# Encoder layer: bidirectional gated linear attention, differential attention, gated feed-forward

A Trainium2 kernel in Tile, and a series of changes to it. Each change is traced through the code, then its result is given.

Weights stream from DRAM through `raw` into `whi` and `wlo` pairs; TensorE forms three-term products while `pump()` advances generators in `side` that do head work and regrouping between matmuls. The mixing stage uses `mixp` and `work`; after `drain()`, the last `w_out` products and `mixctx.close()`, the pool `ffn` takes over those bytes beside `const`, `wpool`, `big` and `small`. The feed-forward part runs in two phases, each with up products per 512-column chunk and then down products over pairs of 512-column output chunks, using seven products in place of eight at the steps in `S_UP` and `S_DOWN`; Tile derives all waits from the recorded tile accesses. The shapes in use are `NK` = 16, `NH` = 8, `DEPTH` = 1, 292 columns of `params`, and six chunks in the longer phase, so `nkp` = 24. The Trainium skill's page "SBUF — State Buffer" gives 224 KiB per partition less 16 KiB of DMA scratch, which is about 208 KiB, and tiles are padded to 32 bytes per partition.

## The inputs

The reference program's inputs, by name, type and shape:

~~~text
x: float32 [1, 256, 2048]
norm_mix_w: float32 [1, 2048]
w_in: float32 [1, 2048, 8192]
hg_lb_logits: float32 [2, 1, 1024]
hg_onorm_w: float32 [1, 128]
da_qnorm_w: float32 [1, 64]
da_knorm_w: float32 [1, 64]
da_lambda: float32 [1, 4, 64]
da_subln_w: float32 [1, 128]
w_out: float32 [1, 2048, 2048]
norm_ffn_w: float32 [1, 2048]
w_gate: float32 [1, 2048, 5632]
w_up: float32 [1, 2048, 5632]
w_down: float32 [1, 5632, 2048]
~~~

## The kernel

This version passes the check below.

~~~python
import math
from collections import deque
from contextlib import ExitStack
import numpy as np
import concourse.bass as bass
import concourse.tile as tile
from concourse import mybir
from concourse.masks import make_identity
from concourse._compat import with_exitstack
F32 = mybir.dt.float32
F32R = mybir.dt.float32r
BF16 = mybir.dt.bfloat16
U8 = mybir.dt.uint8
AF = mybir.ActivationFunctionType
ALU = mybir.AluOpType
AX = mybir.AxisListType
PSUM = bass.MemoryType.PSUM
P = 128
SEQ = 256
TT = SEQ // P
NC = 512
HPC = NC // P
KG = 4
DH = 64
Q = 32
NQ = P // Q
EPS = 1e-6
WARMUP, X_AT = 13, 30
X_CUTS = [2, 2]
KU = 2
RAW_BUFS, HL_BUFS, HAT_BUFS = 5, 3, 5
HL_MORE = 2
PHASES = 2
S_UP = (2, 4)
S_DOWN = ((1, 3, 5, 7), (1, 3, 5))
EVERY_IN, EVERY_OUT, EVERY_FFN, WIDTH = 1, 1, 2, 2
LB_FLOOR = 1e-30
LB_CEIL = 1.0 - 1e-6
LEVELS = [1, 2, 4, 8, 16, 32, 64]
LAM_INIT = 0.8 - 0.6 * math.exp(-0.3 * 0)
def sub_ap(t, off, dims):
    a = t[:] if not isinstance(t, bass.AP) else t
    return bass.AP(a.tensor, a.offset + off, [list(a.ap[0])] + [list(d) for d in dims])
@with_exitstack
def encoder_layer(ctx: ExitStack, tc: tile.TileContext, xT, xr, w_in, w_out, w_gate, w_up, w_down,
                  nmix_w, params,
                  dist, masks, out):
    nc = tc.nc
    NK = xT.shape[1]
    D = NK * P
    NCH_IN = w_in.shape[0]
    G = NCH_IN // 8
    NH = G * HPC
    NCH_D = w_out.shape[0]
    NF = w_gate.shape[0]
    NKF = NF * HPC
    NKG = NK // KG
    DEPTH = (params.shape[1] - NK - 4 - 4 * DH) // (2 * NH)
    const = ctx.enter_context(tc.tile_pool(name="const", bufs=1))
    wpool = ctx.enter_context(tc.tile_pool(name="wpool", bufs=4))
    big = ctx.enter_context(tc.tile_pool(name="big", bufs=1))
    small = ctx.enter_context(tc.tile_pool(name="small", bufs=4))
    mixctx = ctx.enter_context(ExitStack())
    mixp = mixctx.enter_context(tc.tile_pool(name="mixp", bufs=1))
    work = mixctx.enter_context(tc.tile_pool(name="work", bufs=2))
    dram = ctx.enter_context(tc.tile_pool(name="dram", bufs=4, space=bass.MemoryType.DRAM))
    ps_mm = ctx.enter_context(tc.tile_pool(name="ps_mm", bufs=3, space=PSUM))
    ps_tp = ctx.enter_context(tc.tile_pool(name="ps_tp", bufs=2, space=PSUM))
    ps_sc = ctx.enter_context(tc.tile_pool(name="ps_sc", bufs=3, space=PSUM))
    class Stream:
        def __init__(self, srcs, items):
            self.srcs, self.items, self.raw, self.parts = srcs, items, {}, {}
            self.nl = self.ns = self.at = self.nx = 0
            self.more = None
        def cuts(self, u):
            return [slice(k, k + 1) for k in range(KU)] if u == 0 else [slice(0, KU)]
        def load(self, upto):
            while self.nl <= min(upto, len(self.srcs) - 1):
                raw = wpool.tile([P, KU, NC], F32, tag="raw", name="raw", bufs=RAW_BUFS)
                for k in self.cuts(self.nl):
                    self.last_load = nc.sync.dma_start(out=raw[:, k, :], in_=self.srcs[self.nl][:, k, :])
                self.raw[self.nl] = raw
                self.nl += 1
        def hl_tiles(self):
            pool, n = wpool, ""
            if self.more is not None:
                if self.nx % (HL_BUFS + HL_MORE) % 2 and self.nx % (HL_BUFS + HL_MORE) < 2 * HL_MORE:
                    pool, n = self.more, "2"
                self.nx += 1
            return (pool.tile([P, KU, NC], F32R, tag=t + n, name=t, bufs=HL_MORE if n else HL_BUFS)
                    for t in ("whi", "wlo"))
        def split(self, upto):
            while self.ns <= min(upto, len(self.items) - 1):
                kind, *us = self.items[self.ns]
                self.load(max(us))
                hi, lo = self.hl_tiles()
                with tc.high_priority():
                    tt = nc.vector.tensor_tensor
                    if kind == "unit":
                        raw, cuts = self.raw[us[0]], self.cuts(us[0])
                    elif kind == "last":
                        raw, cuts = self.raw[us[0]], [slice(1, 2)]
                    else:
                        r1, r2 = (self.raw[u] for u in us)
                        if kind == "first sums":
                            raw, cuts = r2, [slice(0, KU)]
                            tt(out=r2[:, 1, :], in0=r2[:, 1, :], in1=r2[:, 0, :], op=ALU.subtract)
                            tt(out=r2[:, 0, :], in0=r2[:, 0, :], in1=r1[:, 0, :], op=ALU.subtract)
                        else:
                            raw, cuts = r1, [slice(0, KU)]
                            tt(out=r1[:, 0, :], in0=r2[:, 1, :], in1=r1[:, 0, :], op=ALU.add)
                            tt(out=r1[:, 1, :], in0=r1[:, 1, :], in1=r1[:, 0, :], op=ALU.subtract)
                    for k in cuts:
                        nc.scalar.copy(out=hi[:, k, :], in_=raw[:, k, :])
                        self.last_split = tt(out=lo[:, k, :], in0=raw[:, k, :], in1=hi[:, k, :].bitcast(F32),
                                             op=ALU.subtract)
                self.parts[self.ns] = (hi, lo)
                self.ns += 1
        def next(self):
            i = self.at
            self.at += 1
            ahead = HL_BUFS - 2 + (HL_MORE if self.more is not None else 0)
            j = min(i + ahead, len(self.items) - 1)
            if self.items[i][0] == "unit" and self.more is None:
                self.load(self.items[j][1] + RAW_BUFS)
            self.split(j)
            if self.more is not None:
                nxt = self.items[j + 1:j + 4]
                self.load(min([min(it[1:]) for it in nxt], default=len(self.srcs)) + RAW_BUFS - 1)
            return self.parts.pop(i)
    def halves(src):
        return [src[:, i * KU:(i + 1) * KU, :] for i in range(KG // KU)]
    nmw = const.tile([P, NK], F32, name="nmw")
    nc.scalar.dma_start(out=nmw, in_=nmix_w)
    h_hi = big.tile([P, NK, SEQ], F32R, tag="hhi", name="h_hi")
    h_lo = big.tile([P, NK, SEQ], F32R, tag="hlo", name="h_lo")
    xsb = big.tile([P, TT, D], F32, tag="x", name="xsb")
    order = []
    for g in range(G):
        order += [(1, g), (2, g), (0, g), (3, g), (4, g), (5, g), (6, g), (7, g)]
    KO1 = list(range(0, 2 * NH - HPC))
    KO2 = list(range(2 * NH - HPC, 2 * NH))
    srcs = []
    for kind, g in order:
        for kg in range(NKG):
            srcs += halves(w_in[kind * G + g, kg])
    for c in range(NCH_D):
        for kg in range(len(KO1) // KG):
            srcs += halves(w_out[c, kg])
    for c in range(NCH_D):
        srcs += halves(w_out[c, len(KO1) // KG])
    items = [("unit", u) for u in range(len(srcs))]
    def pair_plan(pick, n, s):
        steps = []
        def unit(c, i):
            srcs.append(pick(c, i))
            return len(srcs) - 1
        for i in range(max(s) + 1):
            if i in s:
                u, v = unit(0, i), unit(1, i)
                items.extend((("unit", u), ("last", v), ("first sums", u, v), ("second sums", u, v)))
                steps.append(("seven", i))
            else:
                for c in range(2):
                    items.append(("unit", unit(c, i)))
                    steps.append(("plain", i, c))
        for c in range(2):
            for i in range(max(s) + 1, n):
                items.append(("unit", unit(c, i)))
                steps.append(("plain", i, c))
        return steps
    def half(src, i):
        return halves(src[i // 2])[i % 2]
    phases, up_plan, down_plan = [], {}, {}
    for ph in range(PHASES):
        f0, f1 = -(-NF * ph // PHASES), -(-NF * (ph + 1) // PHASES)
        phases.append(range(f0, f1))
        for f in phases[ph]:
            up_plan[f] = pair_plan(lambda c, i: half((w_gate, w_up)[c][f], i), NK // 2, S_UP)
        for cp in range(NCH_D // 2):
            down_plan[ph, cp] = pair_plan(lambda c, i: half(w_down[2 * cp + c], 2 * f0 + i),
                                          2 * (f1 - f0), S_DOWN[ph])
    stream = Stream(srcs, items)
    warm = work.tile([P, NC], BF16, tag="junk", name="warm", bufs=1)
    nc.vector.memset(warm, 0.0)
    wps = ps_tp.tile([P, NC], F32, tag="tp", name="wps")
    for _ in range(WARMUP):
        nc.tensor.matmul(out=wps, lhsT=warm[:, :P], rhs=warm, start=True, stop=True)
    def split_x(xt, k0, n):
        for k in range(n):
            kk = k0 + k
            nc.scalar.activation(out=h_hi[:, kk, :], in_=xt[:, kk % KG, :], func=AF.Copy, scale=nmw[:, kk:kk + 1])
            nc.vector.scalar_tensor_tensor(out=h_lo[:, kk, :], in0=xt[:, kk % KG, :], scalar=nmw[:, kk:kk + 1],
                                           in1=h_hi[:, kk, :].bitcast(F32), op0=ALU.mult, op1=ALU.subtract)
    k0 = 0
    for n in X_CUTS + [KG] * (NKG - 1):
        if k0 % KG == 0:
            xt = work.tile([P, KG, SEQ], F32, tag="zs", name="xt", bufs=2)
        nc.sync.dma_start(out=xt[:, k0 % KG:k0 % KG + n, :], in_=xT[:, k0:k0 + n, :])
        k0 += n
        upto = min(-(-k0 // KU) - 1, RAW_BUFS - 1)
        stream.load(upto)
        split_x(xt, k0 - n, n)
        if upto < HL_BUFS:
            stream.split(upto)
    ident = const.tile([P, P], F32, name="ident")
    make_identity(nc, ident)
    nhalf = const.tile([P, 8], F32, name="nhalf")
    nc.gpsimd.memset(nhalf, -0.5)
    dist_sb = const.tile([P, TT, SEQ], F32, name="dist_sb")
    masks_sb = const.tile([P, len(LEVELS), P], U8, name="masks_sb")
    vec = const.tile([P, params.shape[1]], F32, name="vec")
    nfw = vec[:, 0:NK]
    onw, qnw, kn1, slw = (vec[:, NK + i:NK + i + 1] for i in range(4))
    nlb = 2 * NH * DEPTH
    lbx = vec[:, NK + 4:NK + 4 + nlb].rearrange("p (a h l) -> p a h l", a=2, l=DEPTH)
    lq4 = vec[:, NK + 4 + nlb:].rearrange("p (a b d) -> p a b d", a=2, b=2)
    knw = const.tile([P, 2], F32, name="knw")
    lprod = const.tile([P, 2, DH], F32, name="lprod")
    lsum = const.tile([P, 2], F32, name="lsum")
    lexp = const.tile([P, 2], F32, name="lexp")
    lamv = const.tile([P, TT, 2], F32, name="lamv")
    lbm = const.tile([P, 2, NH], F32, name="lbm")
    lb = const.tile([P, 2, NH], F32, name="lb")
    lbf = const.tile([P, 2, NH], F32, name="lbf")
    oml = const.tile([P, 2, NH], F32, name="oml")
    lbd = const.tile([P, 2, NH], F32, name="lbd")
    ssq1 = const.tile([P, TT, NCH_D], F32, name="ssq1")
    rstd1 = const.tile([P, TT], F32, name="rstd1")
    def rsqrt_mean(ss, n, cols, name):
        v = small.tile([P, cols], F32, tag=f"v{cols}", name=name + "_v")
        nc.vector.tensor_scalar(out=v, in0=ss, scalar1=1.0 / n, scalar2=EPS, op0=ALU.mult, op1=ALU.add)
        r = small.tile([P, cols], F32, tag=f"r{cols}", name=name)
        nc.gpsimd.tensor_tensor(out=r, in0=v, in1=nhalf[:, :cols], op=ALU.pow)
        return r
    def token_rstd(ssq, r):
        tot = small.tile([P, TT], F32, tag="tot", name="tot")
        nc.vector.tensor_reduce(out=tot, in_=ssq, axis=AX.X, op=ALU.add)
        nc.vector.tensor_scalar(out=tot, in0=tot, scalar1=1.0 / D, scalar2=EPS, op0=ALU.mult, op1=ALU.add)
        nc.gpsimd.tensor_tensor(out=r, in0=tot, in1=nhalf[:, :TT], op=ALU.pow)
    def later(out, in_):
        with tc.issue_after(stream.last_load.ins):
            nc.sync.dma_start(out=out, in_=in_)
    def setup():
        for _ in range(X_AT):
            yield
        for c in range(NCH_D):
            cs = slice(c * NC, (c + 1) * NC)
            later(xsb[:, :, cs], xr[:, :, cs])
            for tt in range(TT):
                junk = work.tile([P, NC], F32, tag="junk", name="junk", bufs=1)
                nc.scalar.activation(out=junk, in_=xsb[:, tt, cs], func=AF.Square, accum_out=ssq1[:, tt, c:c + 1])
            yield
            yield
        token_rstd(ssq1, rstd1)
        kept["rstd1"] = True
        yield
        later(vec, params)
        later(dist_sb, dist)
        yield
        masks_f = work.tile([P, len(LEVELS), P], F32, tag="pk", name="masks_f")
        later(masks_f, masks)
        nc.gpsimd.tensor_copy(out=masks_sb, in_=masks_f)
        yield
        nc.vector.memset(knw, 0.0)
        for m in range(2):
            nc.vector.tensor_copy(out=knw[m * DH:(m + 1) * DH, m:m + 1], in_=kn1[m * DH:(m + 1) * DH, :])
        nc.vector.tensor_scalar(out=qnw, in0=qnw, scalar1=DH ** -0.5, scalar2=None, op0=ALU.mult)
        nc.vector.tensor_scalar(out=slw, in0=slw, scalar1=1.0 - LAM_INIT, scalar2=None, op0=ALU.mult)
        nc.vector.tensor_tensor(out=lprod, in0=lq4[:, :, 0, :], in1=lq4[:, :, 1, :], op=ALU.mult)
        nc.vector.tensor_reduce(out=lsum, in_=lprod, axis=AX.X, op=ALU.add)
        nc.scalar.activation(out=lexp, in_=lsum, func=AF.Exp)
        nc.vector.memset(lamv, 1.0)
        for tt in range(TT):
            nc.vector.tensor_tensor(out=lamv[:, tt, 1:2], in0=lexp[:, 1:2], in1=lexp[:, 0:1], op=ALU.subtract)
            nc.vector.tensor_scalar(out=lamv[:, tt, 1:2], in0=lamv[:, tt, 1:2], scalar1=LAM_INIT, scalar2=None,
                                    op0=ALU.subtract)
        yield
        over_depth = lbm.unsqueeze(3).broadcast_to([P, 2, NH, DEPTH])
        nc.vector.tensor_reduce(out=lbm, in_=lbx, axis=AX.X, op=ALU.max)
        nc.vector.tensor_tensor(out=lbx, in0=lbx, in1=over_depth, op=ALU.subtract)
        nc.scalar.activation(out=lbx, in_=lbx, func=AF.Exp)
        nc.vector.tensor_reduce(out=lbm, in_=lbx, axis=AX.X, op=ALU.add)
        nc.vector.reciprocal(out=lbm, in_=lbm)
        nc.vector.tensor_tensor(out=lbx, in0=lbx, in1=over_depth, op=ALU.mult)
        nc.vector.tensor_tensor(out=lb, in0=lbx[:, :, :, 0], in1=lbx[:, :, :, 0], op=ALU.subtract)
        nc.vector.tensor_scalar(out=lb, in0=lb, scalar1=0.0, scalar2=LB_CEIL, op0=ALU.max, op1=ALU.min)
        nc.vector.tensor_scalar(out=lbf, in0=lb, scalar1=LB_FLOOR, scalar2=None, op0=ALU.max)
        nc.vector.tensor_scalar(out=oml, in0=lb, scalar1=-1.0, scalar2=1.0, op0=ALU.mult, op1=ALU.add)
        nc.vector.tensor_tensor(out=lbd, in0=lb, in1=lbf, op=ALU.subtract)
        yield
    kept = {}
    side = deque([setup()])
    turn = [0]
    def pump():
        while side:
            i = turn[0] % min(WIDTH, len(side))
            turn[0] = i + 1
            try:
                next(side[i])
                return
            except StopIteration:
                del side[i]
                turn[0] = i
    def drain():
        while side:
            pump()
    def product(a_hi, a_lo, ks, accs, every):
        nu = len(ks) // KU
        slot = 0
        for i in range(nu):
            whi, wlo = stream.next()
            for tt in range(TT):
                acc = accs[tt]
                for k in range(KU):
                    kk = ks[i * KU + k]
                    hi = a_hi[:, kk, tt * P:(tt + 1) * P]
                    lo = a_lo[:, kk, tt * P:(tt + 1) * P]
                    first = i == 0 and k == 0
                    last = i == nu - 1 and k == KU - 1
                    nc.tensor.matmul(out=acc, lhsT=hi, rhs=whi[:, k, :], start=first, stop=False)
                    nc.tensor.matmul(out=acc, lhsT=hi, rhs=wlo[:, k, :], start=False, stop=False)
                    nc.tensor.matmul(out=acc, lhsT=lo, rhs=whi[:, k, :], start=False, stop=last)
                    slot += 1
                    if every and slot % every == 0:
                        pump()
    def new_accs(other=False):
        pool, tag = (ps_sc, "sc") if other else (ps_mm, "mm")
        return [pool.tile([P, NC], F32, tag=tag, name="acc") for _ in range(TT)]
    m_hi = mixp.tile([P, 2 * NH, SEQ], F32R, name="m_hi")
    m_lo = mixp.tile([P, 2 * NH, SEQ], F32R, name="m_lo")
    def settle(n):
        u = stream.at
        for _ in range(2 * HPC * n):
            yield
            if stream.at >= u + n:
                break
    def regroup(dst, src, tmp, far=3):
        for tt in range(TT):
            with tc.issue_after(stream.last_split.ins):
                nc.vector.transpose(out=tmp[:, :, :, tt, :],
                                    in_=src[:, tt, :].rearrange("p (k b c) -> p b k c", b=NQ, c=Q))
            yield
        via = dram.tile([P, NQ, HPC * TT * Q], F32, tag="via", name="via")
        for q in range(NQ):
            later(via[:, q, :].rearrange("(b c) r -> c b r", c=Q),
                  tmp[q * Q:(q + 1) * Q].rearrange("c b k t i -> c b (k t i)"))
        yield from settle(2)
        later(dst.rearrange("p q k t i -> p (q k t i)"), via.rearrange("p q r -> p (q r)"))
        yield from settle(far)
    def put_mixed(src, head, w):
        tp = ps_tp.tile([P, NC], F32, tag="tp", name="tpo")
        for tt in range(TT):
            nc.tensor.transpose(out=tp[:, tt * P:(tt + 1) * P], in_=src[:, tt, :], identity=ident)
        nc.scalar.activation(out=m_hi[:, head, :], in_=tp[:, :SEQ], func=AF.Copy, scale=w)
        nc.vector.scalar_tensor_tensor(out=m_lo[:, head, :], in0=tp[:, :SEQ], scalar=w,
                                       in1=m_hi[:, head, :].bitcast(F32), op0=ALU.mult, op1=ALU.subtract)
    def head_of(z, hl):
        return z[:, :, hl, :, :].rearrange("p q t i -> p t q i")
    def quarters(a):
        return a.rearrange("p (t q i) -> p t q i", q=NQ, i=Q)
    def gla_head(g, hl):
        while not all((kind, g) in kept for kind in (0, 1, 2)):
            yield
        zf, zb, zq = kept[1, g], kept[2, g], kept[0, g]
        head = g * HPC + hl
        cs = slice(hl * P, (hl + 1) * P)
        pk = work.tile([P, 4, SEQ], F32, tag="pk", name="pk")
        tt6 = work.tile([P, 6, SEQ], F32, tag="six", name="t6")
        t1 = tt6[:, 0:3, :]
        t2 = tt6[:, 3:6, :]
        ks = work.tile([P, SEQ], F32, tag="ks", name="ks")
        st = work.tile([P, TT, SEQ], F32, tag="st", name="st")
        for d, z in enumerate((zf, zb)):
            with tc.issue_after(stream.last_split.ins):
                nc.scalar.activation(out=quarters(t1[:, d, :]), in_=head_of(z, hl), func=AF.Sigmoid)
                nc.scalar.activation(out=quarters(pk[:, 2 + d, :]), in_=head_of(z, hl), func=AF.Sigmoid, scale=-1.0)
        yield
        for d in range(2):
            nc.scalar.activation(out=t1[:, d, :], in_=t1[:, d, :], func=AF.Identity, scale=oml[:, d, head:head + 1],
                                 bias=lbf[:, d, head:head + 1])
            nc.scalar.activation(out=pk[:, 2 + d, :], in_=pk[:, 2 + d, :], func=AF.Identity,
                                 scale=oml[:, d, head:head + 1], bias=lbd[:, d, head:head + 1])
        nc.gpsimd.tensor_copy(out=t1[:, 2, :], in_=t1[:, 0, :])
        yield
        nc.vector.tensor_tensor(out=ks, in0=pk[:, 2, :], in1=pk[:, 3, :], op=ALU.add)
        for d in range(2):
            nc.vector.tensor_tensor(out=quarters(pk[:, d, :]), in0=head_of(zq, hl), in1=quarters(t1[:, 1 + d, :]),
                                    op=ALU.mult)
        yield
        stf = st.rearrange("p j t -> p (j t)")
        sdiag = sub_ap(st, 0, [[SEQ + P, TT], [1, P]])
        tot = {"t": t1, "base": 0, "n": SEQ, "next": 0}
        def operands(m):
            hat = work.tile([P, 2, SEQ], F32, tag="hat", name="hat", bufs=HAT_BUFS)
            nb = SEQ // (2 * m)
            nc.scalar.copy(out=sub_ap(hat, 0, [[SEQ, 2], [2 * m, nb], [m, 2], [1, m]]),
                           in_=sub_ap(pk, 0, [[2 * SEQ, 2], [2 * m, nb], [SEQ + m, 2], [1, m]]))
            tcur, tbase, tn = tot["t"], tot["base"], tot["n"]
            for base, tb in ((2 * SEQ, 0), (0, tn)):
                ap = sub_ap(pk, base, [[2 * m, nb], [SEQ + m, 2], [1, m]])
                tap = sub_ap(tcur, tbase + tb + 1, [[2, nb], [tn - 1, 2], [0, m]])
                nc.vector.tensor_tensor(out=ap, in0=ap, in1=tap, op=ALU.mult)
            if m < LEVELS[-1]:
                nc.vector.tensor_tensor(out=sub_ap(t2, tot["next"], [[tn // 2, 3], [1, tn // 2]]),
                                        in0=sub_ap(tcur, tbase, [[tn, 3], [2, tn // 2]]),
                                        in1=sub_ap(tcur, tbase + 1, [[tn, 3], [2, tn // 2]]), op=ALU.mult)
                tot.update(t=t2, base=tot["next"], n=tn // 2)
                tot["next"] += 3 * (tn // 2)
            return hat
        def scores(sc, kk, qq):
            for j in range(TT):
                nc.tensor.matmul(out=sc[:, j, :], lhsT=kk[:, j * P:(j + 1) * P], rhs=qq(j), start=True, stop=True)
        def put(li, sc):
            nc.vector.copy_predicated(sdiag, masks_sb[:, li, :].unsqueeze(1).broadcast_to([P, TT, P]), sc)
        for pair in ((None, 0), (1, 2), (3, 4), (5, 6)):
            hats = [None if li is None else operands(LEVELS[li]) for li in pair]
            yield
            sc = ps_sc.tile([P, 2, TT, P], F32, tag="sc", name="sc")
            for i, hat in enumerate(hats):
                if hat is None:
                    scores(sc[:, i, :, :], ks, lambda j: zq[:, :, hl, j, :])
                else:
                    scores(sc[:, i, :, :], hat[:, 1, :], lambda j: hat[:, 0, j * P:(j + 1) * P])
            yield
            for i, li in enumerate(pair):
                if li is None:
                    nc.scalar.copy(out=sdiag, in_=sc[:, i, :, :])
                else:
                    put(li, sc[:, i, :, :])
            yield
        sc = ps_sc.tile([P, TT, P], F32, tag="sc", name="sc")
        nc.tensor.matmul(out=sc[:, 0, :], lhsT=pk[:, 2, 0:P], rhs=pk[:, 1, P:2 * P], start=True, stop=True)
        nc.tensor.matmul(out=sc[:, 1, :], lhsT=pk[:, 3, P:2 * P], rhs=pk[:, 0, 0:P], start=True, stop=True)
        nc.scalar.copy(out=stf[:, P:3 * P], in_=sc.rearrange("p j t -> p (j t)"))
        yield
        while (3, g) not in kept:
            yield
        v = kept[3, g]
        o = ps_sc.tile([P, TT, P], F32, tag="sc", name="og")
        for tt in range(TT):
            for j in range(TT):
                nc.tensor.matmul(out=o[:, tt, :], lhsT=st[:, j, tt * P:(tt + 1) * P], rhs=v[:, j, cs],
                                 start=j == 0, stop=j == TT - 1)
        yield
        ss = small.tile([P, TT], F32, tag="ss", name="ss")
        osb = work.tile([P, TT, P], F32, tag="osb", name="osb")
        for tt in range(TT):
            nc.scalar.activation(out=osb[:, tt, :], in_=o[:, tt, :], func=AF.Square, accum_out=ss[:, tt:tt + 1])
        r = rsqrt_mean(ss, P, TT, "rgla")
        yield
        while (4, g) not in kept:
            yield
        sg = kept[4, g]
        for tt in range(TT):
            nc.vector.scalar_tensor_tensor(out=osb[:, tt, :], in0=o[:, tt, :], scalar=r[:, tt:tt + 1],
                                           in1=sg[:, tt, cs], op0=ALU.mult, op1=ALU.mult)
        yield
        put_mixed(osb, head, onw[:, 0:1])
        yield
    def att_head(g, hl):
        while not all((kind, g) in kept for kind in (5, 6)):
            yield
        qn, kn = kept[5, g], kept[6, g]
        head = g * HPC + hl
        cs = slice(hl * P, (hl + 1) * P)
        qk = work.tile([P, 6, SEQ], F32R, tag="six", name="qk")
        zs = (head_of(qn, hl), head_of(kn, hl))
        ops = [(0, 1, 0, qnw[:, 0:1]), (2, 4, 1, knw[:, 0:1]), (3, 5, 1, knw[:, 1:2])]
        for hi, lo, i, w in ops:
            with tc.issue_after(stream.last_split.ins):
                nc.scalar.activation(out=quarters(qk[:, hi, :]), in_=zs[i], func=AF.Copy, scale=w)
        for hi, lo, i, w in ops:
            for tt in range(TT):
                ts = slice(tt * P, (tt + 1) * P)
                nc.vector.scalar_tensor_tensor(out=qk[:, lo, ts].rearrange("p (q i) -> p q i", i=Q), in0=zs[i][:, tt],
                                               scalar=w, in1=qk[:, hi, ts].bitcast(F32).rearrange("p (q i) -> p q i", i=Q),
                                               op0=ALU.mult, op1=ALU.subtract)
        yield
        st = work.tile([P, TT, SEQ], F32, tag="st", name="at")
        sums = small.tile([P, TT, 2], F32, tag="sums", name="sums")
        pr = work.tile([P, TT, 2, SEQ], F32, tag="pk", name="pr")
        for tt in range(TT):
            sc = ps_sc.tile([P, 2, SEQ], F32, tag="sc", name="sca")
            tsl = slice(tt * P, (tt + 1) * P)
            nc.tensor.matmul(out=sc, lhsT=qk[:, 0, tsl], rhs=qk[:, 2:4, :], start=True, stop=False)
            nc.tensor.matmul(out=sc, lhsT=qk[:, 0, tsl], rhs=qk[:, 4:6, :], start=False, stop=False)
            nc.tensor.matmul(out=sc, lhsT=qk[:, 1, tsl], rhs=qk[:, 2:4, :], start=False, stop=True)
            yield
            nc.vector.scalar_tensor_tensor(out=pr[:, tt, :, :],
                                           in0=dist_sb[:, tt, :].unsqueeze(1).broadcast_to([P, 2, SEQ]),
                                           scalar=-(2.0 ** (-8.0 * (head + 1) / NH)), in1=sc,
                                           op0=ALU.mult, op1=ALU.add)
            nmax = small.tile([P, 2], F32, tag="nmax", name="nmax")
            nc.vector.tensor_reduce(out=nmax, in_=pr[:, tt, :, :], axis=AX.X, op=ALU.max, negate=True)
            for m in range(2):
                nc.scalar.activation(out=pr[:, tt, m, :], in_=pr[:, tt, m, :], func=AF.Exp, bias=nmax[:, m:m + 1],
                                     accum_out=sums[:, tt, m:m + 1])
            yield
        rr = small.tile([P, TT, 2], F32, tag="rr", name="rr")
        nc.vector.reciprocal(out=rr, in_=sums)
        nc.vector.tensor_tensor(out=rr, in0=rr, in1=lamv, op=ALU.mult)
        yield
        for tt in range(TT):
            p = pr[:, tt, :, :]
            nc.scalar.activation(out=p[:, 1, :], in_=p[:, 1, :], func=AF.Copy, scale=rr[:, tt, 1:2])
            nc.vector.scalar_tensor_tensor(out=p[:, 0, :], in0=p[:, 0, :], scalar=rr[:, tt, 0:1], in1=p[:, 1, :],
                                           op0=ALU.mult, op1=ALU.add)
            tpa = ps_tp.tile([P, TT, P], F32, tag="tp", name="tpa")
            for j in range(TT):
                nc.tensor.transpose(out=tpa[:, j, :], in_=p[:, 0, j * P:(j + 1) * P], identity=ident)
            nc.scalar.copy(out=st[:, :, tt * P:(tt + 1) * P], in_=tpa)
            yield
        while (7, g) not in kept:
            yield
        v = kept[7, g]
        o = ps_sc.tile([P, TT, P], F32, tag="sc", name="oa")
        for tt in range(TT):
            for j in range(TT):
                nc.tensor.matmul(out=o[:, tt, :], lhsT=st[:, j, tt * P:(tt + 1) * P], rhs=v[:, j, cs],
                                 start=j == 0, stop=j == TT - 1)
        yield
        ss = small.tile([P, TT], F32, tag="ss", name="ssa")
        osb = work.tile([P, TT, P], F32, tag="osb", name="osba")
        for tt in range(TT):
            nc.scalar.activation(out=osb[:, tt, :], in_=o[:, tt, :], func=AF.Square, accum_out=ss[:, tt:tt + 1])
        r = rsqrt_mean(ss, P, TT, "ratt")
        yield
        for tt in range(TT):
            nc.scalar.activation(out=osb[:, tt, :], in_=o[:, tt, :], func=AF.Copy, scale=r[:, tt:tt + 1])
        yield
        put_mixed(osb, NH + head, slw[:, 0:1])
        yield
    def evac_in(kind, g, accs):
        if kind in (0, 1, 2, 5, 6):
            t = work.tile([P, TT, NC], F32, tag="zs", name=f"z{kind}", bufs=2)
        elif kind in (3, 7):
            t = work.tile([P, TT, NC], F32, tag="v", name="v")
        else:
            t = work.tile([P, TT, NC], F32, tag="sg", name="sg", bufs=1)
        for tt in range(TT):
            rs = rstd1[:, tt:tt + 1]
            if kind == 4:
                nc.scalar.activation(out=t[:, tt, :], in_=accs[tt], func=AF.Sigmoid, scale=rs)
                nc.vector.scalar_tensor_tensor(out=t[:, tt, :], in0=accs[tt], scalar=rs, in1=t[:, tt, :],
                                               op0=ALU.mult, op1=ALU.mult)
            else:
                nc.scalar.activation(out=t[:, tt, :], in_=accs[tt], func=AF.Copy, scale=rs if "rstd1" in kept else 1.0)
        if kind in (5, 6):
            for tt in range(TT):
                sq = work.tile([P, NC], F32, tag="junk", name="sq", bufs=1)
                nc.scalar.activation(out=sq, in_=t[:, tt, :], func=AF.Square)
                ss = small.tile([P, 8], F32, tag="ss8", name="ss8")
                nc.vector.tensor_reduce(out=ss, in_=sq.rearrange("p (h d) -> p h d", d=DH), axis=AX.X, op=ALU.add)
                r = rsqrt_mean(ss, DH, 8, "rqk")
                tv = t[:, tt, :].rearrange("p (h d) -> p h d", d=DH)
                nc.vector.tensor_tensor(out=tv, in0=tv, in1=r.unsqueeze(2).broadcast_to([P, 8, DH]), op=ALU.mult)
        if kind in (0, 1, 2, 5, 6):
            side.append(turned(kind, g, t, "rstd1" not in kept))
        else:
            kept[(kind, g)] = t
    def turned(kind, g, t, raw):
        if raw:
            while "rstd1" not in kept:
                yield
            for tt in range(TT):
                nc.vector.tensor_scalar(out=t[:, tt, :], in0=t[:, tt, :], scalar1=rstd1[:, tt:tt + 1], scalar2=None,
                                        op0=ALU.mult)
                yield
        zt = work.tile([P, NQ, HPC, TT, Q], F32, tag="zt", name=f"zt{kind}", bufs=3)
        yield from regroup(zt, t, work.tile([P, NQ, HPC, TT, Q], F32, tag="zq", name="zq", bufs=1),
                           5 if kind in (0, 1, 2) and g == 0 else 3)
        kept[(kind, g)] = zt
    for kind, g in order:
        accs = new_accs()
        product(h_hi, h_lo, list(range(NK)), accs, EVERY_IN)
        evac_in(kind, g, accs)
        if kind == 0:
            side.extend(gla_head(g, hl) for hl in range(HPC))
        if kind == 6:
            side.extend(att_head(g, hl) for hl in range(HPC))
    while len(side) > HPC:
        pump()
    for c in range(NCH_D):
        accs = new_accs()
        product(m_hi, m_lo, KO1, accs, EVERY_OUT)
        for tt in range(TT):
            xs = xsb[:, tt, c * NC:(c + 1) * NC]
            nc.vector.tensor_tensor(out=xs, in0=accs[tt], in1=xs, op=ALU.add)
    drain()
    h2_hi = big.tile([P, NK, SEQ], F32R, tag="hhi", name="h2_hi")
    h2_lo = big.tile([P, NK, SEQ], F32R, tag="hlo", name="h2_lo")
    ssq2 = const.tile([P, TT, NCH_D], F32, name="ssq2")
    for c in range(NCH_D):
        accs = new_accs()
        product(m_hi, m_lo, KO2, accs, 0)
        for tt in range(TT):
            xs = xsb[:, tt, c * NC:(c + 1) * NC]
            nc.vector.tensor_tensor(out=xs, in0=accs[tt], in1=xs, op=ALU.add)
            junk = work.tile([P, NC], F32, tag="junk", name="junk2", bufs=1)
            nc.scalar.activation(out=junk, in_=xs, func=AF.Square, accum_out=ssq2[:, tt, c:c + 1])
        for k2 in range(HPC // 2):
            tp = ps_tp.tile([P, 2, SEQ], F32, tag="tp", name="tpx")
            for k1 in range(2):
                kk = c * HPC + k2 * 2 + k1
                for tt in range(TT):
                    nc.tensor.transpose(out=tp[:, k1, tt * P:(tt + 1) * P], in_=xsb[:, tt, kk * P:(kk + 1) * P],
                                        identity=ident)
            for k1 in range(2):
                kk = c * HPC + k2 * 2 + k1
                nc.scalar.activation(out=h2_hi[:, kk, :], in_=tp[:, k1, :], func=AF.Copy, scale=nfw[:, kk:kk + 1])
                nc.vector.scalar_tensor_tensor(out=h2_lo[:, kk, :], in0=tp[:, k1, :], scalar=nfw[:, kk:kk + 1],
                                               in1=h2_hi[:, kk, :].bitcast(F32), op0=ALU.mult, op1=ALU.subtract)
    rstd2 = const.tile([P, TT], F32, name="rstd2")
    token_rstd(ssq2, rstd2)
    mixctx.close()
    ffn = ctx.enter_context(tc.tile_pool(name="ffn", bufs=2))
    def sums_of(a11, a21, a12, a22, s):
        tt = nc.vector.tensor_tensor
        tt(out=s[0], in0=a21, in1=a22, op=ALU.add)
        tt(out=s[2], in0=a11, in1=a21, op=ALU.subtract)
        tt(out=s[1], in0=s[0], in1=a11, op=ALU.subtract)
        tt(out=s[3], in0=a12, in1=s[1], op=ALU.subtract)
    def split_sums(s, s_hi, s_lo, a_hi, a_lo, kk):
        for hi, lo, x in ((s_hi, s_lo, s[:, 0:3, :]), (a_hi[:, kk, P:2 * P], a_lo[:, kk, P:2 * P], s[:, 3, :])):
            nc.scalar.copy(out=hi, in_=x)
            nc.vector.tensor_tensor(out=lo, in0=x, in1=hi.bitcast(F32), op=ALU.subtract)
    class Acts:
        def __init__(self, a_hi, a_lo, s_hi, s_lo, s):
            self.a, self.s, self.at = (a_hi, a_lo), (s_hi, s_lo), {i: j for j, i in enumerate(s)}
            self.ready = None
        def tile(self, kk, tt):
            return tuple(a[:, kk, tt * P:(tt + 1) * P] for a in self.a)
        def wait(self, i):
            while i not in self.ready:
                pump()
        def sum(self, i, n):
            return self.tile(2 * i, 1) if n == 3 else tuple(s[:, self.at[i], n, :] for s in self.s)
    def pair_product(steps, acts, x, m, every, fold):
        todo = []
        for st in steps:
            if st[0] == "plain":
                _, i, c = st
                todo.append([(x[c][tt], acts.tile(2 * i + k, tt), k) for tt in range(TT) for k in range(KU)])
            else:
                i = st[1]
                todo.append([(m[0], acts.tile(2 * i, 0), 0), (x[0][0], acts.tile(2 * i + 1, 0), 1)])
                todo.append([(x[1][0], acts.sum(i, 3), 1)])
                todo.append([(m[1], acts.sum(i, 0), 0), (m[3], acts.sum(i, 2), 1)])
                todo.append([(m[2], acts.sum(i, 1), 0), (x[0][1], acts.tile(2 * i + 1, 1), 1)])
        left = {}
        for group in todo:
            for acc, _, _ in group:
                left[id(acc)] = left.get(id(acc), 0) + 1
        total, slot = dict(left), 0
        pair_of = [st[1] for st in steps for _ in range(1 if st[0] == "plain" else 4)]
        for i, group in zip(pair_of, todo):
            acts.wait(i)
            whi, wlo = stream.next()
            for acc, (hi, lo), k in group:
                first = left[id(acc)] == total[id(acc)]
                left[id(acc)] -= 1
                nc.tensor.matmul(out=acc, lhsT=hi, rhs=whi[:, k, :], start=first, stop=False)
                nc.tensor.matmul(out=acc, lhsT=hi, rhs=wlo[:, k, :], start=False, stop=False)
                nc.tensor.matmul(out=acc, lhsT=lo, rhs=whi[:, k, :], start=False, stop=left[id(acc)] == 0)
                slot += 1
                if slot % every == 0:
                    pump()
            if fold is not None and not any(left[id(a)] for a in m):
                fold()
                fold = None
    pairs = [0]
    def new_pair_accs():
        def take(pool, tag, names):
            return [pool.tile([P, NC], F32, tag=tag, name=n) for n in names]
        if pairs[0] % 2 == 0:
            x00, x01, m1 = take(ps_sc, "sc", ("x00", "x01", "m1"))
            x10, x11, m5 = take(ps_mm, "mm", ("x10", "x11", "m5"))
            m6, m7 = take(ps_tp, "tp", ("m6", "m7"))
        else:
            m1, m5, x00 = take(ps_sc, "sc", ("m1", "m5", "x00"))
            m6, m7, x01 = take(ps_mm, "mm", ("m6", "m7", "x01"))
            x10, x11 = take(ps_tp, "tp", ("x10", "x11"))
        pairs[0] += 1
        x, m = [[x00, x01], [x10, x11]], [m1, m5, m6, m7]
        return x, m
    n_up = len(S_UP)
    hs_hi = ffn.tile([P, n_up, 3, P], F32R, name="hs_hi", bufs=1)
    hs_lo = ffn.tile([P, n_up, 3, P], F32R, name="hs_lo", bufs=1)
    def put_sums():
        yield from settle(2)
        stream.more = ffn
        for j, i in enumerate(S_UP):
            r = ffn.tile([P, 2, SEQ], F32, tag="sm", name="r")
            s = ffn.tile([P, 4, P], F32, tag="sm", name="s")
            with tc.issue_after(stream.last_split.ins):
                nc.vector.tensor_tensor(out=r, in0=h2_hi[:, 2 * i:2 * i + 2, :].bitcast(F32),
                                        in1=h2_lo[:, 2 * i:2 * i + 2, :].bitcast(F32), op=ALU.add)
            sums_of(r[:, 0, 0:P], r[:, 0, P:], r[:, 1, 0:P], r[:, 1, P:], [s[:, n, :] for n in range(4)])
            yield
            split_sums(s, hs_hi[:, j], hs_lo[:, j], h2_hi, h2_lo, 2 * i)
            yield
            h_ready.add(i)
    side.append(put_sums())
    h_ready = set(range(NK // 2)) - set(S_UP)
    h_acts = Acts(h2_hi, h2_lo, hs_hi, hs_lo, S_UP)
    h_acts.ready = h_ready
    nkp = max(len(p) for p in phases) * HPC
    n_down = max(len(s) for s in S_DOWN)
    def put_u(f, u, ph, u_hi, u_lo, us_hi, us_lo, ready):
        tmp, ut = (ffn.tile([P, NQ, HPC, TT, Q], F32, tag="ut", name=n) for n in ("uq", "ut"))
        yield from regroup(ut, u, tmp)
        k0 = (f - phases[ph][0]) * HPC
        us = ut.rearrange("p q k t i -> p (k t) q i")
        hi, lo = (a[:, k0:k0 + HPC, :].rearrange("p k (t q i) -> p (k t) q i", q=NQ, i=Q) for a in (u_hi, u_lo))
        with tc.issue_after(stream.last_split.ins):
            nc.scalar.copy(out=hi, in_=us)
        yield
        nc.vector.tensor_tensor(out=lo, in0=us, in1=hi.bitcast(F32), op=ALU.subtract)
        yield
        for j, i in enumerate(S_DOWN[ph]):
            if 2 * i // HPC * HPC == k0:
                k = 2 * i - k0
                s = ffn.tile([P, 4, P], F32, tag="sm", name="s")
                sums_of(ut[:, :, k, 0, :], ut[:, :, k, 1, :], ut[:, :, k + 1, 0, :], ut[:, :, k + 1, 1, :],
                        [s[:, n, :].rearrange("p (q i) -> p q i", i=Q) for n in range(4)])
                yield
                split_sums(s, us_hi[:, j], us_lo[:, j], u_hi, u_lo, 2 * i)
                yield
        ready.update((k0 // 2, k0 // 2 + 1))
    for ph, fs in enumerate(phases):
        u_hi, u_lo = (ffn.tile([P, nkp, SEQ], F32R, tag=t, name=t, bufs=1) for t in ("u_hi", "u_lo"))
        us_hi, us_lo = (ffn.tile([P, n_down, 3, P], F32R, tag=t, name=t, bufs=1) for t in ("us_hi", "us_lo"))
        ready = set()
        for f in fs:
            x, m = new_pair_accs()
            u = ffn.tile([P, TT, NC], F32, tag="u", name="u")
            v = ffn.tile([P, TT, NC], F32, tag="v2", name="v", bufs=1)
            def fold():
                tt = nc.vector.tensor_tensor
                nc.scalar.copy(out=u[:, 0, :], in_=m[0])
                tt(out=u[:, 1, :], in0=u[:, 0, :], in1=m[2], op=ALU.add)
                tt(out=v[:, 0, :], in0=u[:, 1, :], in1=m[1], op=ALU.add)
                tt(out=u[:, 1, :], in0=u[:, 1, :], in1=m[3], op=ALU.add)
                tt(out=v[:, 1, :], in0=u[:, 1, :], in1=m[1], op=ALU.add)
            pair_product(up_plan[f], h_acts, x, m, EVERY_FFN, fold)
            for tt in range(TT):
                nc.vector.tensor_tensor(out=u[:, tt, :], in0=u[:, tt, :], in1=x[0][tt], op=ALU.add)
                nc.scalar.activation(out=u[:, tt, :], in_=u[:, tt, :], func=AF.Silu, scale=rstd2[:, tt:tt + 1])
            for tt in range(TT):
                nc.vector.tensor_tensor(out=v[:, tt, :], in0=v[:, tt, :], in1=x[1][tt], op=ALU.add)
                nc.vector.scalar_tensor_tensor(out=u[:, tt, :], in0=v[:, tt, :], scalar=rstd2[:, tt:tt + 1],
                                               in1=u[:, tt, :], op0=ALU.mult, op1=ALU.mult)
            side.append(put_u(f, u, ph, u_hi, u_lo, us_hi, us_lo, ready))
        u_acts = Acts(u_hi, u_lo, us_hi, us_lo, S_DOWN[ph])
        u_acts.ready = ready
        for cp in range(NCH_D // 2):
            x, m = new_pair_accs()
            xs = [[xsb[:, tt, (2 * cp + c) * NC:(2 * cp + c + 1) * NC] for tt in range(TT)] for c in range(2)]
            def fold():
                t = ffn.tile([P, NC], F32, tag="v2", name="t", bufs=1)
                def add(to, what):
                    nc.vector.tensor_tensor(out=to, in0=to, in1=what, op=ALU.add)
                nc.scalar.copy(out=t, in_=m[0])
                add(xs[0][0], t)
                add(t, m[2])
                add(xs[1][0], t)
                add(xs[1][0], m[1])
                add(t, m[3])
                add(xs[0][1], t)
                add(xs[1][1], t)
                add(xs[1][1], m[1])
            pair_product(down_plan[ph, cp], u_acts, x, m, EVERY_FFN, fold)
            for c in range(2):
                for tt in range(TT):
                    nc.vector.tensor_tensor(out=xs[c][tt], in0=x[c][tt], in1=xs[c][tt], op=ALU.add)
                    if ph == PHASES - 1:
                        nc.sync.dma_start(out=out[tt * P:(tt + 1) * P, (2 * cp + c) * NC:(2 * cp + c + 1) * NC],
                                          in_=xs[c][tt])
def _pieces(w):
    k, n = w.shape
    return w.reshape(k // (KG * P), KG, P, n // NC, NC).transpose(3, 0, 2, 1, 4)
def _layout(i):
    d = i["x"].shape[-1]
    nk = d // P
    x = i["x"].reshape(SEQ, d)
    nh = i["hg_lb_logits"].shape[-1] // P
    dep = i["hg_lb_logits"].shape[1]
    t = np.arange(SEQ)
    dist = np.abs(t[:, None] - t[None, :]).astype(np.float32)
    s = np.arange(P)
    masks = np.zeros((P, len(LEVELS), P), np.float32)
    for li, m in enumerate(LEVELS):
        masks[:, li, :] = (s[:, None] // (2 * m) == s[None, :] // (2 * m)) & (s[:, None] // m != s[None, :] // m)
    col = lambda a, r: np.tile(a.reshape(-1), r).reshape(P, 1)
    return {
        "xT": x.T.reshape(nk, P, SEQ).transpose(1, 0, 2),
        "xr": x.reshape(TT, P, d).transpose(1, 0, 2),
        "w_in": _pieces(i["w_in"][0]),
        "w_out": _pieces(i["w_out"][0]),
        "w_gate": _pieces(i["w_gate"][0]),
        "w_up": _pieces(i["w_up"][0]),
        "w_down": _pieces(i["w_down"][0]),
        "nmix_w": i["norm_mix_w"].reshape(nk, P).T,
        "params": np.concatenate([
            i["norm_ffn_w"].reshape(nk, P).T,
            col(i["hg_onorm_w"], 1), col(i["da_qnorm_w"], 2), col(i["da_knorm_w"], 2), col(i["da_subln_w"], 1),
            i["hg_lb_logits"].reshape(2, dep, nh, P).transpose(3, 0, 2, 1).reshape(P, 2 * nh * dep),
            np.broadcast_to(i["da_lambda"].reshape(1, 4 * DH), (P, 4 * DH))], axis=1),
        "dist": dist.reshape(TT, P, SEQ).transpose(1, 0, 2),
        "masks": masks,
    }
def kernel(**inputs):
    import concourse.bacc as _bacc
    from concourse.bass_utils import run_bass_kernel_spmd as _run
    arrays = {k: np.asarray(v) for k, v in inputs.items()}
    d = arrays["x"].shape[-1]
    arrays = {f"in_{k}": np.ascontiguousarray(v) for k, v in _layout(arrays).items()}
    nc = _bacc.Bacc("TRN2", target_bir_lowering=False, num_devices=1)
    args = [nc.dram_tensor(k, a.shape, mybir.dt.from_np(a.dtype), kind="ExternalInput").ap()
            for k, a in arrays.items()]
    args.append(nc.dram_tensor("out", (SEQ, d), F32, kind="ExternalOutput").ap())
    with tile.TileContext(nc, schedule_with_timeline_sim=True) as tc:
        encoder_layer(tc, *args)
    r = _run(nc, [arrays], core_ids=[0])
    return np.asarray(r.results[0]["out"]).reshape(1, SEQ, d)
~~~

## The check

Each version is built for the chip and then run in the instruction-level simulator with its race detector on. The run must end, and the outputs must be finite and agree with the reference within bounds. A version can fail by a data race (a PSUM bank conflict among them), a semaphore race, a deadlock, NaN or inf, wrong values, a read of memory that it has not written, or a refusal by the build. The simulator fills memory that was never written with NaN and refuses most reads of bytes that still belong to an earlier tile. Tile gives a tile its slot at its first write; tiles of one tag take their slots in the order in which the code first writes them, while other ready work may be reordered; a deadlock over slots is found when the kernel is built.

## Change 1, to the kernel above

~~~diff
--- before.py
+++ after.py
@@ -31,8 +31,8 @@
 RAW_BUFS, HL_BUFS, HAT_BUFS = 5, 3, 5
 HL_MORE = 2
 PHASES = 2
-S_UP = (2, 4)
-S_DOWN = ((1, 3, 5, 7), (1, 3, 5))
+S_UP = (1, 3, 5)
+S_DOWN = ((1, 3, 5, 7, 9), (1, 3, 5, 7))
 EVERY_IN, EVERY_OUT, EVERY_FFN, WIDTH = 1, 1, 2, 2
 LB_FLOOR = 1e-30
 LB_CEIL = 1.0 - 1e-6
@@ -203,7 +203,7 @@
         split_x(xt, k0 - n, n)
         if upto < HL_BUFS:
             stream.split(upto)
-    ident = const.tile([P, P], F32, name="ident")
+    ident = mixp.tile([P, P], F32, name="ident")
     make_identity(nc, ident)
     nhalf = const.tile([P, 8], F32, name="nhalf")
     nc.gpsimd.memset(nhalf, -0.5)
@@ -707,7 +707,15 @@
     h_acts.ready = h_ready
     nkp = max(len(p) for p in phases) * HPC
     n_down = max(len(s) for s in S_DOWN)
-    def put_u(f, u, ph, u_hi, u_lo, us_hi, us_lo, ready):
+    def put_u(f, u, v, ph, u_hi, u_lo, us_hi, us_lo, ready):
+        yield from settle(2)
+        for tt in range(TT):
+            rs = rstd2[:, tt:tt + 1]
+            with tc.issue_after(stream.last_split.ins):
+                nc.scalar.activation(out=u[:, tt, :], in_=u[:, tt, :], func=AF.Silu, scale=rs)
+            nc.vector.scalar_tensor_tensor(out=u[:, tt, :], in0=v[:, tt, :], scalar=rs, in1=u[:, tt, :],
+                                           op0=ALU.mult, op1=ALU.mult)
+            yield
         tmp, ut = (ffn.tile([P, NQ, HPC, TT, Q], F32, tag="ut", name=n) for n in ("uq", "ut"))
         yield from regroup(ut, u, tmp)
         k0 = (f - phases[ph][0]) * HPC
@@ -738,38 +746,38 @@
             v = ffn.tile([P, TT, NC], F32, tag="v2", name="v", bufs=1)
             def fold():
                 tt = nc.vector.tensor_tensor
+                t = ffn.tile([P, NC], F32, tag="sm", name="t")
                 nc.scalar.copy(out=u[:, 0, :], in_=m[0])
-                tt(out=u[:, 1, :], in0=u[:, 0, :], in1=m[2], op=ALU.add)
-                tt(out=v[:, 0, :], in0=u[:, 1, :], in1=m[1], op=ALU.add)
-                tt(out=u[:, 1, :], in0=u[:, 1, :], in1=m[3], op=ALU.add)
-                tt(out=v[:, 1, :], in0=u[:, 1, :], in1=m[1], op=ALU.add)
+                for c in range(2):
+                    nc.scalar.copy(out=v[:, c, :], in_=m[1])
+                tt(out=t, in0=u[:, 0, :], in1=m[2], op=ALU.add)
+                tt(out=u[:, 1, :], in0=t, in1=m[3], op=ALU.add)
+                nc.gpsimd.dma_start(out=v[:, 0, :], in_=t, accum_op=ALU.add)
+                nc.gpsimd.dma_start(out=v[:, 1, :], in_=u[:, 1, :], accum_op=ALU.add)
             pair_product(up_plan[f], h_acts, x, m, EVERY_FFN, fold)
+            xg = ffn.tile([P, TT, NC], F32, tag="ut", name="xg")
             for tt in range(TT):
-                nc.vector.tensor_tensor(out=u[:, tt, :], in0=u[:, tt, :], in1=x[0][tt], op=ALU.add)
-                nc.scalar.activation(out=u[:, tt, :], in_=u[:, tt, :], func=AF.Silu, scale=rstd2[:, tt:tt + 1])
+                nc.scalar.copy(out=xg[:, tt, :], in_=x[0][tt])
+            nc.gpsimd.dma_start(out=u, in_=xg, accum_op=ALU.add)
             for tt in range(TT):
                 nc.vector.tensor_tensor(out=v[:, tt, :], in0=v[:, tt, :], in1=x[1][tt], op=ALU.add)
-                nc.vector.scalar_tensor_tensor(out=u[:, tt, :], in0=v[:, tt, :], scalar=rstd2[:, tt:tt + 1],
-                                               in1=u[:, tt, :], op0=ALU.mult, op1=ALU.mult)
-            side.append(put_u(f, u, ph, u_hi, u_lo, us_hi, us_lo, ready))
+            side.append(put_u(f, u, v, ph, u_hi, u_lo, us_hi, us_lo, ready))
         u_acts = Acts(u_hi, u_lo, us_hi, us_lo, S_DOWN[ph])
         u_acts.ready = ready
         for cp in range(NCH_D // 2):
             x, m = new_pair_accs()
             xs = [[xsb[:, tt, (2 * cp + c) * NC:(2 * cp + c + 1) * NC] for tt in range(TT)] for c in range(2)]
             def fold():
-                t = ffn.tile([P, NC], F32, tag="v2", name="t", bufs=1)
-                def add(to, what):
-                    nc.vector.tensor_tensor(out=to, in0=to, in1=what, op=ALU.add)
-                nc.scalar.copy(out=t, in_=m[0])
-                add(xs[0][0], t)
-                add(t, m[2])
-                add(xs[1][0], t)
-                add(xs[1][0], m[1])
-                add(t, m[3])
-                add(xs[0][1], t)
-                add(xs[1][1], t)
-                add(xs[1][1], m[1])
+                t = ffn.tile([P, 2, NC], F32, tag="v2", name="t12", bufs=1)
+                t3 = ffn.tile([P, NC], F32, tag="sm", name="t3")
+                tt = nc.vector.tensor_tensor
+                nc.scalar.copy(out=t[:, 0, :], in_=m[0])
+                tt(out=t[:, 1, :], in0=t[:, 0, :], in1=m[2], op=ALU.add)
+                tt(out=t3, in0=t[:, 1, :], in1=m[3], op=ALU.add)
+                for c in range(2):
+                    tt(out=xs[1][c], in0=xs[1][c], in1=m[1], op=ALU.add)
+                for to, what in ((xs[0][0], t[:, 0, :]), (xs[1][0], t[:, 1, :]), (xs[0][1], t3), (xs[1][1], t3)):
+                    nc.gpsimd.dma_start(out=to, in_=what, accum_op=ALU.add)
             pair_product(down_plan[ph, cp], u_acts, x, m, EVERY_FFN, fold)
             for c in range(2):
                 for tt in range(TT):
~~~

The change enlarges `S_UP` and `S_DOWN`, moves `ident` to `mixp`, moves the gate's Silu and product into `put_u`, and does several adds as accumulating DMAs. Two things are to be checked: whether `ffn`, with its larger sum tiles, fits in SBUF beside the pools still open after `mixctx.close()`, and whether `put_u` reads each `v` before the next `fold` needs the single `v2` slot.

After `mixctx.close()` four SBUF pools stay open. `wpool` holds five `raw` slots and three each of `whi` and `wlo` at 4 KiB, 45,056 bytes per partition. `big` holds three 16 KiB tiles, 49,152, and `small` ten tags of four 32-byte slots, 1,280. `const` gives up `ident` but keeps `dist_sb` (2,048), `masks_sb` (896), `vec` (1,184), `lprod` (512), `nmw` (64), five 64-byte tiles and nine 32-byte tiles: 5,312.

`ffn` asks 48 KiB for `u_hi` and `u_lo`, 15 for `us_hi` and `us_lo` with `n_down` 5, 9 for `hs_hi` and `hs_lo` with `n_up` 3, 16 for `whi2` and `wlo2`, 8 each for `ut` and `u`, 4 each for `v2` and `sm`. That is 114,688 bytes, and the five pools need 215,488 of about 212,800.

In the next up product `put_u` writes its two reads of `v` at pumps five and six; `fold` follows 45 slots, so 22 pumps. The `v2` order holds, but `ffn` is 2,656 bytes too large to be placed.

Verdict: the build refuses it.

Result: the version was refused by the build.

~~~text
ValueError: Not enough space for pool "ffn" with 112 kb per partition, max_allocated=0 in MemoryType.SB. There was 109.40625 kb per partition left
  Pool allocated at kernel.py:617
  line 832, in kernel: encoder_layer(tc, *args)
~~~

## Change 2, to the kernel above

~~~diff
--- before.py
+++ after.py
@@ -758,18 +758,16 @@
             x, m = new_pair_accs()
             xs = [[xsb[:, tt, (2 * cp + c) * NC:(2 * cp + c + 1) * NC] for tt in range(TT)] for c in range(2)]
             def fold():
-                t = ffn.tile([P, NC], F32, tag="v2", name="t", bufs=1)
-                def add(to, what):
-                    nc.vector.tensor_tensor(out=to, in0=to, in1=what, op=ALU.add)
-                nc.scalar.copy(out=t, in_=m[0])
-                add(xs[0][0], t)
-                add(t, m[2])
-                add(xs[1][0], t)
-                add(xs[1][0], m[1])
-                add(t, m[3])
-                add(xs[0][1], t)
-                add(xs[1][1], t)
-                add(xs[1][1], m[1])
+                t = ffn.tile([P, 2, NC], F32, tag="v2", name="t12", bufs=1)
+                t3 = ffn.tile([P, NC], F32, tag="sm", name="t3")
+                tt = nc.vector.tensor_tensor
+                nc.scalar.copy(out=t[:, 0, :], in_=m[0])
+                tt(out=t[:, 1, :], in0=t[:, 0, :], in1=m[2], op=ALU.add)
+                tt(out=t3, in0=t[:, 1, :], in1=m[3], op=ALU.add)
+                for c in range(2):
+                    tt(out=xs[1][c], in0=xs[1][c], in1=m[1], op=ALU.add)
+                for to, what in ((xs[0][0], t[:, 0, :]), (xs[1][0], t[:, 1, :]), (xs[0][1], t3), (xs[1][1], t3)):
+                    nc.gpsimd.dma_start(out=to, in_=what, accum_op=ALU.add)
             pair_product(down_plan[ph, cp], u_acts, x, m, EVERY_FFN, fold)
             for c in range(2):
                 for tt in range(TT):
~~~

The change rewrites the down projection's `fold` to form its partial sums in `t12` and `t3` and to add them into `xs` by accumulating DMAs from the GpSimd queue. Two things are to be checked: whether each accumulating DMA into `xs` is ordered against the VectorE adds and output DMAs on the same bytes, and whether the `sm` slots can serve `t3` and `put_u`'s `s` in written order.

In `fold`, VectorE adds `m[1]` to `xs[1][0]` and `xs[1][1]`; then four GpSimd-queue DMAs add into four disjoint slices of `xsb`. After `pair_product`, VectorE adds `x[c][tt]` to each slice, and the last phase stores it. The Trainium skill's page "DMA: Bandwidth & Descriptors" says that an accumulate reads its destination and writes it later with nothing holding the bytes, so the earlier access must be awaited. Tile sees each of these accesses in written order on the same tile and places a completion wait between overlapping ones. No slice receives two accumulates in one `fold`.

`sm` has two 2 KiB slots, and `t3` is 2 KiB. An up product has 62 slots and 31 pumps, and the previous chunk's `put_u` ends by the fourteenth, any `s` of it written and read. Index 7 of `S_DOWN` lies in the fourth of six chunks, and the other phase's index 5 in its third, so no `s` is pending at a down `fold`. Both readers of `t3` are written inside that `fold`, so every later `sm` tile waits only on earlier lines. `t12` fills the same 4 KiB as `v`.

Verdict: it passes the check.

Result: the version passed the check.

## Change 3, on top of change 2

~~~diff
--- before.py
+++ after.py
@@ -31,8 +31,8 @@
 RAW_BUFS, HL_BUFS, HAT_BUFS = 5, 3, 5
 HL_MORE = 2
 PHASES = 2
-S_UP = (2, 4)
-S_DOWN = ((1, 3, 5, 7), (1, 3, 5))
+S_UP = (1, 3, 5)
+S_DOWN = ((1, 3, 5, 7, 9), (1, 3, 5, 7))
 EVERY_IN, EVERY_OUT, EVERY_FFN, WIDTH = 1, 1, 2, 2
 LB_FLOOR = 1e-30
 LB_CEIL = 1.0 - 1e-6
@@ -203,12 +203,12 @@
         split_x(xt, k0 - n, n)
         if upto < HL_BUFS:
             stream.split(upto)
-    ident = const.tile([P, P], F32, name="ident")
+    ident = mixp.tile([P, P], F32, name="ident")
     make_identity(nc, ident)
     nhalf = const.tile([P, 8], F32, name="nhalf")
     nc.gpsimd.memset(nhalf, -0.5)
-    dist_sb = const.tile([P, TT, SEQ], F32, name="dist_sb")
-    masks_sb = const.tile([P, len(LEVELS), P], U8, name="masks_sb")
+    dist_sb = mixp.tile([P, TT, SEQ], F32, name="dist_sb")
+    masks_sb = mixp.tile([P, len(LEVELS), P], U8, name="masks_sb")
     vec = const.tile([P, params.shape[1]], F32, name="vec")
     nfw = vec[:, 0:NK]
     onw, qnw, kn1, slw = (vec[:, NK + i:NK + i + 1] for i in range(4))
@@ -707,7 +707,15 @@
     h_acts.ready = h_ready
     nkp = max(len(p) for p in phases) * HPC
     n_down = max(len(s) for s in S_DOWN)
-    def put_u(f, u, ph, u_hi, u_lo, us_hi, us_lo, ready):
+    def put_u(f, u, v, ph, u_hi, u_lo, us_hi, us_lo, ready):
+        yield from settle(2)
+        for tt in range(TT):
+            rs = rstd2[:, tt:tt + 1]
+            with tc.issue_after(stream.last_split.ins):
+                nc.scalar.activation(out=u[:, tt, :], in_=u[:, tt, :], func=AF.Silu, scale=rs)
+            nc.vector.scalar_tensor_tensor(out=u[:, tt, :], in0=v[:, tt, :], scalar=rs, in1=u[:, tt, :],
+                                           op0=ALU.mult, op1=ALU.mult)
+            yield
         tmp, ut = (ffn.tile([P, NQ, HPC, TT, Q], F32, tag="ut", name=n) for n in ("uq", "ut"))
         yield from regroup(ut, u, tmp)
         k0 = (f - phases[ph][0]) * HPC
@@ -738,20 +746,22 @@
             v = ffn.tile([P, TT, NC], F32, tag="v2", name="v", bufs=1)
             def fold():
                 tt = nc.vector.tensor_tensor
+                t = ffn.tile([P, NC], F32, tag="sm", name="t")
                 nc.scalar.copy(out=u[:, 0, :], in_=m[0])
-                tt(out=u[:, 1, :], in0=u[:, 0, :], in1=m[2], op=ALU.add)
-                tt(out=v[:, 0, :], in0=u[:, 1, :], in1=m[1], op=ALU.add)
-                tt(out=u[:, 1, :], in0=u[:, 1, :], in1=m[3], op=ALU.add)
-                tt(out=v[:, 1, :], in0=u[:, 1, :], in1=m[1], op=ALU.add)
+                for c in range(2):
+                    nc.scalar.copy(out=v[:, c, :], in_=m[1])
+                tt(out=t, in0=u[:, 0, :], in1=m[2], op=ALU.add)
+                tt(out=u[:, 1, :], in0=t, in1=m[3], op=ALU.add)
+                nc.gpsimd.dma_start(out=v[:, 0, :], in_=t, accum_op=ALU.add)
+                nc.gpsimd.dma_start(out=v[:, 1, :], in_=u[:, 1, :], accum_op=ALU.add)
             pair_product(up_plan[f], h_acts, x, m, EVERY_FFN, fold)
+            xg = ffn.tile([P, TT, NC], F32, tag="ut", name="xg")
             for tt in range(TT):
-                nc.vector.tensor_tensor(out=u[:, tt, :], in0=u[:, tt, :], in1=x[0][tt], op=ALU.add)
-                nc.scalar.activation(out=u[:, tt, :], in_=u[:, tt, :], func=AF.Silu, scale=rstd2[:, tt:tt + 1])
+                nc.scalar.copy(out=xg[:, tt, :], in_=x[0][tt])
+            nc.gpsimd.dma_start(out=u, in_=xg, accum_op=ALU.add)
             for tt in range(TT):
                 nc.vector.tensor_tensor(out=v[:, tt, :], in0=v[:, tt, :], in1=x[1][tt], op=ALU.add)
-                nc.vector.scalar_tensor_tensor(out=u[:, tt, :], in0=v[:, tt, :], scalar=rstd2[:, tt:tt + 1],
-                                               in1=u[:, tt, :], op0=ALU.mult, op1=ALU.mult)
-            side.append(put_u(f, u, ph, u_hi, u_lo, us_hi, us_lo, ready))
+            side.append(put_u(f, u, v, ph, u_hi, u_lo, us_hi, us_lo, ready))
         u_acts = Acts(u_hi, u_lo, us_hi, us_lo, S_DOWN[ph])
         u_acts.ready = ready
         for cp in range(NCH_D // 2):
~~~

The change enlarges `S_UP` and `S_DOWN`, moves `ident`, `dist_sb` and `masks_sb` to `mixp`, moves the gate's Silu and product into `put_u`, and accumulates into `u` and `v` by DMA. Two things are to be checked: whether `put_u` reads each `v` before the next `fold` needs the single `v2` slot, and whether `ffn` fits in SBUF beside the pools still open after `mixctx.close()`.

`put_u` of chunk f joins `side` after its product and is alone there in the next one, where, if that is an up product, it ends at pump 19 of 30. Pumps fall on every second slot. Pump one records `stream.at` in the first unit; pump five, in the third unit, finds it two higher, so `settle(2)` ends and the `tt` = 0 product reads `v`. Pump six reads `v` for `tt` = 1. `fold` comes after three plain pairs of 8 slots and three sevens of 7: 45 slots, 22 pumps. A down `fold` comes after 75 or 60 slots. Both reads are thus written before any next tile of `v2`. `xg`, `uq` and `ut` take the two `ut` slots in turn, and the last reader of each is written before the next tile of its slot is first written.

`const` now holds `vec` (1,184), `lprod` (512), `nmw` (64), five 64-byte tiles and nine 32-byte tiles, 2,368 bytes. `wpool` takes 45,056, `big` 49,152, `small` 1,280 and `ffn`, with `n_up` 3 and `n_down` 5, 114,688. The sum 212,544 is within about 212,800. The moved tiles have no reader after `mixctx.close()`: heads end at `drain()`, and the `tpx` transposes precede the close.

Verdict: it passes the check.

Result: the version passed the check.

## Change 4, to the kernel above

~~~diff
--- before.py
+++ after.py
@@ -207,8 +207,8 @@
     make_identity(nc, ident)
     nhalf = const.tile([P, 8], F32, name="nhalf")
     nc.gpsimd.memset(nhalf, -0.5)
-    dist_sb = const.tile([P, TT, SEQ], F32, name="dist_sb")
-    masks_sb = const.tile([P, len(LEVELS), P], U8, name="masks_sb")
+    dist_sb = mixp.tile([P, TT, SEQ], F32, name="dist_sb")
+    masks_sb = mixp.tile([P, len(LEVELS), P], U8, name="masks_sb")
     vec = const.tile([P, params.shape[1]], F32, name="vec")
     nfw = vec[:, 0:NK]
     onw, qnw, kn1, slw = (vec[:, NK + i:NK + i + 1] for i in range(4))
~~~

The change allocates `dist_sb` and `masks_sb` from `mixp` instead of `const`, so that their bytes are released at `mixctx.close()`. Two things are to be checked: whether every read of `dist_sb` in `att_head` and of `masks_sb` in `gla_head` is issued before `mixctx.close()`, and whether the `ffn` tiles that take over those bytes are first written only after those reads finish.

`att_head` reads `dist_sb` once per `tt`, sixteen times over eight heads, and `put` inside `gla_head` reads `masks_sb` once per level, 56 times. Both generators run only from `side`. `drain()` pumps until `side` is empty, and it stands before the `KO2` products, which stand before `mixctx.close()`. `put_sums`, `put_u` and both `fold` functions name neither tile. All 72 reads are therefore written ahead of the close.

The readers are VectorE's `scalar_tensor_tensor` and `copy_predicated`, while `ffn` tiles are also written by ScalarE and DMA. A tile's release depends on all its accessors, and an `ffn` tile takes its bytes at its first write, so that write waits for the releases of what lay there, across engines.

The mixing stage's total is unchanged, since 2,944 bytes move between two pools that are both open then. Later, `const` at 2,880, `wpool` at 45,056, `big` at 49,152, `small` at 1,280 and `ffn` at 106 KiB come to 206,912 of about 212,800 bytes.

Verdict: it passes the check.

Result: the version passed the check.

## Change 5, on top of change 3

~~~diff
--- before.py
+++ after.py
@@ -203,7 +203,7 @@
         split_x(xt, k0 - n, n)
         if upto < HL_BUFS:
             stream.split(upto)
-    ident = mixp.tile([P, P], F32, name="ident")
+    ident = const.tile([P, P], F32, name="ident")
     make_identity(nc, ident)
     nhalf = const.tile([P, 8], F32, name="nhalf")
     nc.gpsimd.memset(nhalf, -0.5)
~~~

The change allocates `ident` from `const` instead of `mixp`, so that its bytes stay reserved to the end of the kernel. Two things are to be checked: whether `const`, `wpool`, `big`, `small` and the full `ffn` pool fit together in a partition with `ident` kept, and whether every transpose that takes `ident` reads what `make_identity` wrote.

`const` is open from the first lines to the end and now holds `ident` at 512 bytes per partition, `vec` at 1,184 (292 columns of 4 bytes, padded to 32), `lprod` at 512, `nmw` at 64, five 64-byte tiles and nine 32-byte tiles: 2,880 bytes. Beside it stand `wpool` with eleven 4 KiB slots, 45,056, `big` with three 16 KiB tiles, 49,152, and `small` with forty 32-byte slots, 1,280.

`ffn` adds 48 KiB for `u_hi` and `u_lo`, 16 for `whi2` and `wlo2`, 15 for `us_hi` and `us_lo`, 9 for `hs_hi` and `hs_lo`, 8 each for `u` and `ut`, 4 each for `v2` and `sm`: 114,688 bytes. All five need 213,056 bytes where a partition has about 212,800. The pool is 224 bytes too large, fewer than the 512 that `ident` keeps.

`make_identity(nc, ident)` is written before every transpose in `put_mixed`, `att_head` and the `tpx` loop, and Tile orders those reads behind it. That place holds, but `ffn` has no room when it is allocated.

Verdict: the build refuses it.

Result: the version was refused by the build.

~~~text
ValueError: Not enough space for pool "ffn" with 112 kb per partition, max_allocated=0 in MemoryType.SB. There was 111.78125 kb per partition left
  Pool allocated at kernel.py:617
  line 832, in kernel: encoder_layer(tc, *args)
~~~
